# A change to a kernel

A Trainium2 kernel in raw Bass. Each change is traced through the code before it is run; then its result is given, and at the end why.

## The inputs

From the reference program:

~~~python
D_MODEL = 2048
BATCH = 1
SEQ = 256
DEPTH = 2
CHUNK = 64
N_MIXERS = 2
N_A = (DEPTH + N_MIXERS - 1) // N_MIXERS
N_B = DEPTH // N_MIXERS
NORM_EPS = 1e-6
SGU_BLOCK = 128
SGU_WIDTH = 2 * D_MODEL
SGU_GROUPS = 16
SGU_GROUP_DIM = SGU_WIDTH // SGU_GROUPS
MLA_HEADS = 16
Q_LORA_RANK = 448
KV_LORA_RANK = 512
QK_NOPE_DIM = 128
QK_ROPE_DIM = 64
V_HEAD_DIM = 128
MLA_WIDTH = MLA_HEADS * V_HEAD_DIM
ROPE_THETA = 10000.0
Q_BLOCK = 128
DEPTH_2 = 1
HG_HEADS = 8
HG_KDIM = 128
HG_VDIM = 128
HG_QF = HG_HEADS * HG_KDIM
HG_WIDTH = HG_HEADS * HG_VDIM
HG_CHUNK = 64
AT_HEADS = 16
AT_KV_HEADS = 2
AT_HEAD_DIM = 64
AT_GROUP = AT_HEADS // AT_KV_HEADS
AT_WIDTH = AT_HEADS * AT_HEAD_DIM
AT_KV_WIDTH = AT_KV_HEADS * AT_HEAD_DIM
WINDOW = 128
BLOCK = 128
D_FF = 4 * D_MODEL
EPS = 1e-6
SPLIT_SIZES = (HG_QF, HG_QF, HG_WIDTH, HG_WIDTH, AT_WIDTH, AT_KV_WIDTH, AT_KV_WIDTH, D_MODEL, D_MODEL)
D_IN = sum(SPLIT_SIZES)
_drawn_inputs = setup_inputs
def setup_inputs(seed=0):
    out = dict(first_inputs(seed))
    for name, value in second_inputs(seed + 1).items():
        if name != "x":
            out[name + "_2"] = value
    return out
def setup_inputs(seed=0):
    import zlib
    import numpy as np
    out = dict(_drawn_inputs(seed))
    spreads = {}
    factors = {'ada_b': 2.765,
     'sgu_norm_g': 5.411,
     'sgu_b_s': 4.506,
     'mla_q_norm_g': 7.779,
     'mla_kv_norm_g': 3.465,
     'q_norm_2': 3.831,
     'k_norm_2': 5.216,
     'sinks_2': 27.317}
    for name, (base, spread) in spreads.items():
        noise = np.random.default_rng([zlib.crc32(name.encode()), seed]).standard_normal(out[name].shape)
        drawn = base * np.exp(spread * noise) if base else spread * noise
        out[name] = __import__('jax').numpy.asarray(drawn.astype(out[name].dtype))
    for name, factor in factors.items():
        out[name] = (out[name] * factor).astype(out[name].dtype)
    return out
~~~

## The kernel

This version passes the check below. Parts that the changes do not touch are left out, as marked.

~~~python
from contextlib import ExitStack, contextmanager
import concourse.bass as bass
import numpy as np
from concourse import mybir
ALU = mybir.AluOpType
ACT = mybir.ActivationFunctionType
F32 = mybir.dt.float32
F32R = mybir.dt.float32r
BF16 = mybir.dt.bfloat16
U32 = mybir.dt.uint32
AX = mybir.AxisListType.X
P = 128
T = 2
S = 256
# ... lines 15 to 81 left out
HEADS_C = 2 * HEADS_W
def slot_chunks(h):
    group_ends = h % 4 == 3
    q = [("q", h + 1)]
    if h == HEADS - 1:
        return [("z", 2 * h + 1)]
    if group_ends:
        g = h // 4 + 1
        return [("k", 2 * g), ("k", 2 * g + 1)] + q + [("z", 2 * h + 1), ("v", 2 * g), ("v", 2 * g + 1), ("z", 2 * h + 2)]
    return q + [("z", 2 * h + 1), ("z", 2 * h + 2)]
def head_chunks():
    chunks = [("k", 0), ("k", 1), ("v", 0), ("v", 1), ("q", 0), ("z", 0)]
    for h in range(HEADS):
        chunks += slot_chunks(h)
    return chunks
PIECES = ((0, 0), (0, 1), (1, 0), (1, 1), (0, 2), (1, 2), (0, 3), (1, 3))
PAIRS = tuple((t, p) for t in range(2) for p in range(4)) + tuple((t, p) for p in range(4, 8) for t in range(2))
TILE_PAIRS = tuple((t, p) for t in range(2) for p in range(8))
def turned_place(k):
    return k + 8 if k < 8 else k - 4 if k < 12 else k - 12
def raw_of(chunk):
    g = chunk // 2
    if g < FIRST:
        j = g % PHASE_W
        return ADA_HEAD + g // PHASE_W * (PHASE_W + PHASE_A) + j + (min(j, PHASE_A) if g < FIRST - PHASE_W else (j + 1) // 3)
    if g < U_FIRST:
        return ADA_HEAD + PHASES * PHASE_A - 4 + g + (g - FIRST) // 2
    if g < U_LAST:
        return ADA_HEAD + PHASES * PHASE_A - 4 + g + (U_FIRST - FIRST) // 2 + (g - U_FIRST) // 4 * 3 + max(g % 4 - 1, 0)
    return ADA_HEAD + PHASES * PHASE_A + g + (min(g, MIXED) - FIRST) // 2 + min(max(g - HEADS_W, 0), 32) // 2 + (g == MIXED - 1)
def build(nc, d, out):
    ctx = ExitStack()
    with ctx:
        def sb(name, shape, dt=F32):
            return ctx.enter_context(nc.sbuf_tensor(name, shape, dt))
        def sem(name):
            return ctx.enter_context(nc.semaphore(name))
        cst = sb("cst", [P, C_END])
        va, vb = sb("va", [P, A_ROWS]), sb("vb", [P, B_ROWS])
        mod = sb("mod", [P, 2, 48])
        cond = sb("cond", [P, KT])
        hscale = sb("hscale", [P, KT])
        gpost = sb("gpost", [P, KT])
        ones = sb("ones", [P, 1])
        rows = sb("rows", [P, 272])
        ss, var, sd, rstd = (sb(k, [P, T]) for k in ("ss", "var", "sd", "rstd"))
        bss = sb("bss", [P, T, 4])
        xss = sb("xss", [P, T, 4])
        early = sb("early", [P, 1])
        cnt = sb("cnt", [P, T, 8, 6])
        agg, nmr = sb("agg", [P, 2 * T]), sb("nmr", [P, T])
        tick = sb("tick", [P, RAWS + 1])
        a_hi = ctx.enter_context(nc.sbuf_tensor("a_hi", [P, KT, S], F32R, align_bytes=2 * CW))
        a_lo = ctx.enter_context(nc.sbuf_tensor("a_lo", [P, KT, S], F32R, align_bytes=2 * CW))
        hi = ctx.enter_context(nc.sbuf_tensor("hi", [P, CHUNKS, CW], F32R, align_bytes=2 * CW))
        lo = ctx.enter_context(nc.sbuf_tensor("lo", [P, CHUNKS, CW], F32R, align_bytes=2 * CW))
        x = sb("x", [P, T, D])
        v = sb("v", [P, T, W2])
        y = sb("y", [P, T, D])
        raw = sb("raw", [P, RAWS, 2 * CW])
        stage = sb("stage", [P, T, NB])
        tf = sb("tf", [P, 2, NB])
        acc, acc_s, acc_b = sb("acc", [P, NB]), sb("acc_s", [P, NB]), sb("acc_b", [P, NB])
        with nc.sbuf_tensor("ws", [P, 16, P], F32) as ws, nc.sbuf_tensor("wt", [P, 16, P], F32) as wt, \
                nc.sbuf_tensor("gain", [P, W2], F32) as gain:
            xt = gain[:, :].rearrange("p (k s) -> p k s", k=KT)
        with ExitStack() as over:
            def ov(name, shape):
                return over.enter_context(nc.sbuf_tensor(name, shape, F32))
            qt_all = ov("qt_all", [P, 8, S])
            kt_all = ov("kt_all", [P, 2, S])
            v_at = ov("v_at", [P, T, P])
            qt_cur = ov("qt_cur", [P, S])
            swa_s = ov("swa_s", [P, 384])
            swa_pt = ov("swa_pt", [P, 384])
            h_qf = ov("h_qf", [P, 2, T, P])
            h_k, h_g, h_v, h_gate = (ov(k, [P, T, P]) for k in ("h_k", "h_g", "h_v", "h_gate"))
            h_junk = over.enter_context(nc.sbuf_tensor("h_junk", [P, T, P], BF16))
            h_cum = ov("h_cum", [P, S])
            h_e = ov("h_e", [P, 4, S])
# ... lines 162 to 168 stand in the diff
        h_q, h_f, kdup = h_qf[:, 0, :, :], h_qf[:, 1, :, :], h_qf
        oml, lb = tf[:, :, :].rearrange("p a b -> p (a b)"), stage[:, :, :].rearrange("p a b -> p (a b)")
        h_d = acc[:, :].rearrange("p (a b) -> p a b", a=2)
        grow = v[:, 0, 0:D]
        block_junk = tf[:, :, :].rearrange("p a b -> p (a b)").bitcast(BF16)
        vflat = v[:, :, :].rearrange("p t n -> p (t n)")
        tile_junk = acc_b[:, :].bitcast(BF16)
        gated_junk = acc_s[:, :].bitcast(BF16)
        turned_x = tf[:, :, :].rearrange("p a (b e s) -> p (a b) e s", b=2, e=2)
        junk = stage[:, :, :].rearrange("p t n -> p (t n)").bitcast(BF16)
        m_qn, m_t, m_kr, m_qr = (y[:, 0, k * S:(k + 1) * S] for k in range(4))
        m_v = y[:, 0, 4 * S:8 * S].rearrange("p (t c) -> p t c", t=T)
        m_kn = y[:, 1, 4 * S:8 * S]
        m_s, m_pt = y[:, 1, 0:384], y[:, 1, 384:768]
        m_max, m_sum, m_rec = y[:, 1, 768:770], y[:, 1, 770:772], y[:, 1, 772:774]
        m_t2 = tf[:, 0, 0:S]
        ident = cst[:, C_ID:C_ID + P]
        tri = cst[:, C_TRI:C_TRI + P]
        ps = ctx.enter_context(nc.psum_tensor("ps", [P, 8, NB], F32))
        landed = [sem(f"raw_landed{k}") for k in range(RAWS)]
        raw_free, hi_ready, lo_ready, chunk_used = (sem(k) for k in ("raw_free", "hi_ready", "lo_ready", "chunk_used"))
        acc_free, stage_free = sem("acc_free"), sem("stage_free")
        small_landed, x_landed, gain_landed, rows_landed = (sem(k) for k in ("small_landed", "x_landed", "gain_landed", "rows_landed"))
        set_up = sem("set_up")
        vec_turned, vec_kept, cond_ready = sem("vec_turned"), sem("vec_kept"), sem("cond_ready")
        ada_acc, ada_summed, ada_kept = sem("ada_acc"), sem("ada_summed"), sem("ada_kept")
        t_turned, t_kept, t_hi, t_lo = (sem(k) for k in ("t_turned", "t_kept", "t_hi", "t_lo"))
        n_ss, n_var, n_sd, n_rstd, n_out = (sem(k) for k in ("n_ss", "n_var", "n_sd", "n_rstd", "n_out"))
        v_ready, ln_done, sp_turned, sp_kept, sp_mixed, vm_act, vm_vec = (sem(k) for k in ("v_ready", "ln_done", "sp_turned", "sp_kept", "sp_mixed", "vm_act", "vm_vec"))
        gain_cols, gate_rows, x_updated = sem("gain_cols"), sem("gate_rows"), sem("x_updated")
        dv_step, po_step = sem("dv_step"), sem("po_step")
        c_ready, kr_kept = sem("c_ready"), sem("kr_kept")
        m_qn_kept, m_kn_kept, m_v_kept, m_roped, m_scored, m_maxed, m_exped, m_turned, m_ptk, m_pv, m_rcp, m_out = (
            sem(k) for k in ("m_qn_kept", "m_kn_kept", "m_v_kept", "m_roped", "m_scored", "m_maxed", "m_exped", "m_turned", "m_ptk", "m_pv", "m_rcp", "m_out"))
        y_ready = sem("y_ready")
        q_cur, w_scored, w_maxed, w_exped, w_turned, w_ptk, w_pv, w_rcp, w_out = (
            sem(k) for k in ("q_cur", "w_scored", "w_maxed", "w_exped", "w_turned", "w_ptk", "w_pv", "w_rcp", "w_out"))
        h_in, h_fg, h_log, h_turned, h_cumk, h_diff, h_exp, h_prod, h_amm, h_am, h_ktk, h_upd, h_st, h_om, h_sq, h_v1, h_sd1, h_done = (
            sem(f"h_{k}") for k in ("in", "fg", "log", "turned", "cumk", "diff", "exp", "prod", "amm", "am", "ktk", "upd", "st", "om", "sq", "v1", "sd1", "done"))
        q_ss, q_sd, q_normed, q_turned, q_kept = (sem(k) for k in ("q_ss", "q_sd", "q_normed", "q_turned", "q_kept"))
        stored, ws_landed, ln_scaled = sem("stored"), sem("ws_landed"), sem("ln_scaled")
        vu_done = sem("vu_done")
        block_sq, gate_kept, y_gated = sem("block_sq"), sem("gate_kept"), sem("y_gated")
        half_done, x_done = sem("half_done"), sem("x_done")
        xt_kept, rounded, scales, centred = sem("xt_kept"), sem("rounded"), sem("scales"), sem("centred")
        lb_diff, lb_exp, h_gn, h_kf = (sem(k) for k in ("lb_diff", "lb_exp", "h_gn", "h_kf"))
        wt_zero, h_a_zero = sem("wt_zero"), sem("h_a_zero")
        lb_ready = sem("lb_ready")
        block = ctx.enter_context(nc.Block())
        def kslab(w, r, col, width=NB, kts=4):
            return w.rearrange("(k p) n -> p k n", p=P)[:, kts * r:kts * (r + 1), bass.ds(col, width)]
        def load(sp, n, *parts):
            k = n.raw.base % RAWS
            sp.wait_ge(raw_free, n.raw.at(1))
            for place, source, adds in parts:
                sp.dma_start(place(raw[:, k, :]), source).then_inc(landed[k], adds)
            n.raw.base += 1
        def whole(kts=4, width=NB):
            return lambda s: s[:, 0:kts * width].rearrange("p (k n) -> p k n", k=kts)
        def sp_block(sp, n, w, col, k0=0, slabs=4, ada=None, half=0):
            for g in range(slabs):
                load(sp, n, (whole(), kslab(w, k0 + g, col), LAND))
                if ada is not None and g % 2:
                    load(sp, n, (whole(), kslab(ada[0], 2 * half + g // 2, ada[1]), LAND))
        def sp_pairs(sp, n, w, col, n_turns, k0=0, slabs=4, ada=None):
            per = 8 * slabs // 4 + (4 if ada is not None else 0)
            with turns(sp, n, n_turns, raw=per) as i:
                for b in range(2):
                    a = None if ada is None else (ada[0], i * NB + ada[1])
                    sp_block(sp, n, w, i * (2 * NB) + (col + b * NB), k0, slabs, a, b)
        @block.sync
        def _(sp):
            n = Counts()
            sp.wait_ge(set_up, 2)
            sp.dma_start(cst[:, :], d["constants"]).then_inc(small_landed, 16)
            ra, rb = tf[:, 0, 0:P], tf[:, 0, P:2 * P]
            small = [
                (ra[A_C:A_C + 16], d["c"].rearrange("a (r q) -> (a r) q", q=P)),
                (ra[A_PRE:A_PRE + 32], d["pre_g"].rearrange("a (r q) -> (a r) q", q=P)),
                (ra[A_POST:A_POST + 32], d["post_g"].rearrange("a (r q) -> (a r) q", q=P)),
# ... lines 249 to 499 left out
        def _(act):
# ... lines 501 to 766 left out
            def mixed_turn(half, i, first=False, last=False):
                for e in range(2):
                    act_steps(act, n, 2)
                    act.wait_ge(w_maxed, n.swa.at(1))
                    for t in range(T):
                        c0, c1 = (0, P) if t == 0 else (P, 3 * P)
                        nc.scalar.activation(swa_s[:, c0:c1], swa_s[:, c0:c1], ACT.Exp, bias=w_nm[:, t:t + 1],
                                             accum_out=w_sum[:, t:t + 1]).then_inc(w_exped, 1)
                    nc.scalar.activation(w_es[:, :], w_nm[:, :], ACT.Exp,
# ... lines 776 to 779 left out
                    for t in range(T):
                        nc.scalar.activation(y[:, t, bass.ds(i * P + (1024 + half * 512 + e * 64), 64)],
                                             ps[:, 6, t * 64:(t + 1) * 64], ACT.Copy, scale=w_rec[:, t:t + 1]).then_inc(w_out, 1)
# ... lines 783 to 896 left out
        def then(dve, n, ins):
            ins.then_inc(dv_step, 1)
            n.dv.base += 1
            dve.wait_ge(dv_step, n.dv.at())
# ... lines 901 to 927 left out
        def dve_steps(dve, n, k, last=False, ada=False):
            for s in range(k):
                if not last or s < k - AHEAD:
                    lo_next(dve, n)
                if ada and n.chunk.base % 4 == 0:
                    ada_sum(dve, n, n.chunk.base // 4 % 4)
                n.chunk.base += 1
# ... lines 935 to 944 left out
        def blocks_norm(dve, n):
            n.bsq.base += 8
            dve.wait_ge(block_sq, 2 + n.bsq.base)
            then(dve, n, nc.vector.tensor_reduce(ss[:, :], bss[:, :, :], AX, ALU.add))
# ... lines 949 to 1008 left out
        def layer_in(dve, n, layer):
            then(dve, n, nc.vector.scalar_tensor_tensor(
# ... lines 1011 to 1019 left out
        def dve_tile_ss(dve, n, t, squares):
            then(dve, n, nc.vector.tensor_reduce(ss[:, t:t + 1], squares[:, t:t + 1, :], AX, ALU.add))
# ... lines 1022 to 1066 left out
        def _(dve):
# ... lines 1068 to 1087 left out
            def modulated(p):
# ... lines 1089 to 1091 left out
                then(dve, n, nc.vector.tensor_tensor(mod[:, 0, c4], mod[:, 0, c4], vb[:, B_ADA + 16 + 4 * p:B_ADA + 20 + 4 * p], ALU.add))
# ... lines 1093 to 1118 left out
            for p in range(PHASES):
                for j in range(PHASE_W):
# ... lines 1121 to 1134 left out
                    if p == 3 and j == 9:
# ... lines 1136 to 1138 left out
                        then(dve, n, ins)
# ... lines 1140 to 1181 left out
            then(dve, n, nc.vector.tensor_tensor(mod[:, 0, 32:48], mod[:, 0, 32:48], vb[:, B_ADA + 32:B_ADA + 48], ALU.add))
# ... lines 1183 to 1198 left out
            then(dve, n, nc.vector.tensor_tensor(mod[:, 1, 0:32], mod[:, 1, 0:32], vb[:, B_ADA + 48:B_ADA + 80], ALU.add))
# ... lines 1200 to 1267 left out
            def rotate(bank, c0, to, signal):
                nc.vector.tensor_tensor(m_t[0:64], ps[0:64, bank, c0:c0 + S], cst[0:64, C_ROPE:C_ROPE + S], ALU.mult)
                then(dve, n, nc.vector.tensor_tensor(m_t2[0:64], ps[64:128, bank, c0:c0 + S], cst[64:128, C_ROPE:C_ROPE + S], ALU.mult))
                nc.vector.tensor_tensor(to, m_t[0:64], m_t2[0:64], ALU.add).then_inc(signal, 1)
            def masked(h):
                dve.wait_ge(m_scored, h + 1)
                then(dve, n, nc.vector.scalar_tensor_tensor(out=m_s, in0=ps[:, 6, 0:384], scalar=MLA_SCALE,
                     in1=cst[:, C_MASK:C_MASK + 384], op0=ALU.mult, op1=ALU.add))
                nc.vector.tensor_reduce(m_t[:, 0:1], m_s[:, 0:P], AX, ALU.max)
                then(dve, n, nc.vector.tensor_reduce(m_t[:, 1:2], m_s[:, P:3 * P], AX, ALU.max))
# ... lines 1278 to 1342 left out
            then(dve, n, nc.vector.tensor_tensor(mod[:, 1, 32:48], mod[:, 1, 32:48], vb[:, B_ADA + 80:B_ADA + 96], ALU.add))
# ... lines 1344 to 1353 left out
            then(dve, n, nc.vector.tensor_scalar(rows[:, 128:192], rows[:, 128:192], 0.125, None, ALU.mult))
# ... lines 1355 to 1357 left out
            for k in range(4):
                piece = slice(k * S, (k + 1) * S)
                then(dve, n, nc.vector.reciprocal(lb[:, piece], oml[:, piece]))
                dve_steps(dve, n, 1)
            then(dve, n, nc.vector.tensor_tensor(oml, oml, lb, ALU.mult))
            dve_steps(dve, n, 1)
            then(dve, n, nc.vector.tensor_tensor(lb, oml, oml, ALU.subtract))
# ... lines 1365 to 1383 left out
            n.bsq.base += 1
            dve.wait_ge(block_sq, 2 + n.bsq.base)
            dve_tile_rstd(dve, n, 0)
            normal = lambda t, *blocks: [dve_x_normal(dve, t, b) for b in blocks]
            pairs = lambda *which: [dve_pair(dve, n, i, *TILE_PAIRS[i], None) for i in which]
            normal(0, 0, 1)
            dve_tile_ss(dve, n, 1, bss)
            normal(0, 2, 3)
            dve_tile_gated(dve, 1, banks, 1)
            dve_tile_rstd(dve, n, 1)
            dve_x_update(dve, 1, 0)
            dve_x_update(dve, 1, 1)
            pairs(0, 1)
            dve_x_update(dve, 1, 2)
            dve.wait_ge(acc_free, n.acc.base + 6)
            dve_x_update(dve, 1, 3)
            dve_steps(dve, n, 1)
            pairs(2, 3)
            n.acc.base += 2
            n.sq.base += 4
            dve.wait_ge(n_ss, n.sq.base)
            dve_tile_ss(dve, n, 1, xss)
            dve_tile_rstd(dve, n, 1)
            normal(1, 0, 1)
            dve_steps(dve, n, 1)
            pairs(4, 5)
            normal(1, 2, 3)
            dve_steps(dve, n, 1)
            pairs(6, 7, 8, 9, 10, 11, 12, 13)
            dve_steps(dve, n, 1)
            pairs(14, 15)
            dve_steps(dve, n, 2)
            def head_squares(k, evicted=None):
                h0, h1 = QK_HEADS[k]
                dve.wait_ge(acc_free, n.acc.base + 4 if evicted is None else evicted)
                sq = v[:, :, W2 - NB:W2 - NB + 64 * (h1 - h0)]
                then(dve, n, nc.vector.tensor_tensor(sq, y[:, :, 64 * h0:64 * h1], y[:, :, 64 * h0:64 * h1], ALU.mult))
                for t in range(T):
                    ins = nc.vector.tensor_reduce(nrm[:, 0, t, h0:h1], sq[:, t, :].rearrange("p (h c) -> p h c", c=64), AX, ALU.add)
                then(dve, n, ins)
                nc.vector.tensor_scalar(nrm[:, 0, :, h0:h1], nrm[:, 0, :, h0:h1], 1.0 / 64, EPS, ALU.mult, ALU.add).then_inc(q_ss, 1)
            def head_norms(k):
                h0, h1 = QK_HEADS[k]
                dve.wait_ge(q_sd, k + 1)
                then(dve, n, nc.vector.reciprocal(nrm[:, 2, :, h0:h1], nrm[:, 1, :, h0:h1]))
                for t in range(T):
                    yh = y[:, t, 64 * h0:64 * h1].rearrange("p (h c) -> p h c", c=64)
                    ins = nc.vector.tensor_tensor(yh, yh, nrm[:, 2, t, h0:h1].unsqueeze(2).broadcast_to([P, h1 - h0, 64]), ALU.mult)
                then(dve, n, ins)
                for t in range(T):
                    yh = y[:, t, 64 * h0:64 * h1].rearrange("p (h c) -> p h c", c=64)
                    if k:
                        ins = nc.vector.tensor_tensor(yh, yh, rows[:, 128:192].unsqueeze(1).broadcast_to([P, 8, 64]), ALU.mult)
                    else:
                        for e in range(2):
                            nc.vector.tensor_tensor(kdup[:, t, :, e * 64:(e + 1) * 64], yh,
                                                    rows[:, 192:256].unsqueeze(1).broadcast_to([P, 2, 64]), ALU.mult)
                        ins = nc.vector.tensor_copy(v_at[:, t, :], y[:, t, 1152:1280])
                ins.then_inc(q_normed, 1)
            def heads_kept(first, last):
                for g in range(first, last):
                    dve.wait_ge(q_turned, g + 1)
                    to = qt_all[:, 2 * g - 2:2 * g, :] if g else kt_all[:, :, :]
                    nc.vector.tensor_copy(to, ps[:, 4 + (g if g < 3 else 2 + g % 2), :].rearrange("p (k s) -> p k s", k=2)).then_inc(q_kept, 1)
            n.acc.base += 2
            dve_steps(dve, n, 2)
            head_squares(0)
            dve_steps(dve, n, 2)
            head_norms(0)
            dve_steps(dve, n, 2)
            dve_steps(dve, n, 2)
            n.acc.base += 2
            dve_steps(dve, n, 2)
            head_squares(1)
            dve_steps(dve, n, 2)
            head_norms(1)
            dve_steps(dve, n, 3)
            heads_kept(0, 3)
            dve_steps(dve, n, 1)
            n.acc.base += 2
# ... lines 1464 to 1479 stand in the diff
                    dve.wait_ge(w_turned, n.swa.at(1))
                    nc.vector.tensor_copy(swa_pt[:, :], ps[:, 5, 0:384]).then_inc(w_ptk, 1)
                    dve_steps(dve, n, 1)
                    n.swa.base += 1
                n.acc.base += 2
                if first:
                    head_squares(2, queries)
                dve_steps(dve, n, 2)
                dve.wait_ge(h_cumk, n.hg.at(1))
                cum = h_cum[:, :].rearrange("p (c s) -> p c s", s=64)
                for k, at in ((0, 31), (1, 63)):
                    ins = nc.vector.tensor_tensor(h_d[:, k, :].rearrange("p (c s) -> p c s", s=64), cum,
                                                  cum[:, :, at:at + 1].broadcast_to([P, 4, 64]), ALU.subtract)
                ins.then_inc(h_diff, 1)
                dve.wait_ge(h_exp, 4 * n.hg.at(1))
                qt, kt = ps[:, 4, 0:S], ps[:, 4, S:2 * S]
                nc.vector.tensor_tensor(h_e[:, 0, :], h_e[:, 0, :], qt, ALU.mult)
                nc.vector.tensor_tensor(h_e[:, 1, :], h_e[:, 1, :], kt, ALU.mult)
                nc.vector.tensor_tensor(h_cum[:, :], h_e[:, 2, :], qt, ALU.mult)
                nc.vector.tensor_tensor(h_e[:, 3, :], h_e[:, 3, :], kt, ALU.mult).then_inc(h_prod, 1)
                dve_steps(dve, n, 3)
                dve.wait_ge(h_amm, n.hg.at(1))
                nc.vector.memset(tick[:, RAWS:RAWS + 1], 0.0)
                for t in range(T):
                    ins = nc.vector.copy_predicated(h_a[:, t, :], tri.bitcast(U32), ps[:, 6, t * P:(t + 1) * P])
                ins.then_inc(h_am, 1)
                dve.wait_ge(h_upd, n.hg.at(1))
                then(dve, n, nc.vector.tensor_copy(h_s[:, 0, :], ps[:, 7, 256:384]))
                then(dve, n, nc.vector.scalar_tensor_tensor(out=h_s[:, 1, :], in0=h_s[:, 0, :], scalar=h_e[:, 2, 127:128],
                     in1=ps[:, 6, 256:384], op0=ALU.mult, op1=ALU.add))
                nc.vector.scalar_tensor_tensor(out=h_s[:, 2, :], in0=h_s[:, 1, :], scalar=h_e[:, 2, 191:192],
                                               in1=ps[:, 7, 384:512], op0=ALU.mult, op1=ALU.add).then_inc(h_st, 1)
                dve_steps(dve, n, 2)
                dve.wait_ge(h_sq, 2 * n.hg.at(1))
                nc.vector.tensor_scalar(h_n[:, 0, :], h_n[:, 0, :], 1.0 / P, EPS, ALU.mult, ALU.add).then_inc(h_v1, 1)
                dve.wait_ge(h_sd1, n.hg.at(1))
                then(dve, n, nc.vector.reciprocal(h_n[:, 2, :], h_n[:, 1, :]))
                dve.wait_ge(h_gn, n.hg.at(1))
                for t in range(T):
                    ins = nc.vector.scalar_tensor_tensor(out=y[:, t, bass.ds(i * P + half * 512, P)], in0=ps[:, 5, t * P:(t + 1) * P],
                                                         scalar=h_n[:, 2, t:t + 1], in1=h_gate[:, t, :], op0=ALU.mult, op1=ALU.mult)
                ins.then_inc(h_done, 1)
                n.hg.base += 1
                if first:
                    head_norms(2)
                if last:
                    for g in range(4):
                        dve_split(dve, n, 1, b_hi[:, 2 * g:2 * g + 2, :], b_lo[:, 2 * g:2 * g + 2, :], bank0=4 + g // 2 * 2)
                dve_steps(dve, n, 1)
                n.acc.base += 2
            mixed_turn(0, 0, first=True)
            with turns(dve, n, 3, raw=8, chunk=16, acc=4, swa=2, hg=1, dv=9) as i:
                mixed_turn(0, i + 1)
            heads_kept(3, 5)
            with turns(dve, n, 3, raw=8, chunk=16, acc=4, swa=2, hg=1, dv=9) as i:
                mixed_turn(1, i)
            mixed_turn(1, 3, last=True)
            attended = lambda g: dve_split(dve, n, 1, b_hi[:, 2 * g:2 * g + 2, :], b_lo[:, 2 * g:2 * g + 2, :], bank0=4 + (g - 4) // 2 * 2)
            mixed = lambda g: dve_split(dve, n, 1, a_hi[:, 2 * g:2 * g + 2, :], a_lo[:, 2 * g:2 * g + 2, :])
            gained = lambda g: dve_split(dve, n, 1, b_hi[:, 2 * g:2 * g + 2, :], b_lo[:, 2 * g:2 * g + 2, :],
                                         scale=lambda k: va[:, A_FFN + 2 * g + k:A_FFN + 2 * g + k + 1])
            for b in range(4):
                if b:
                    dve_steps(dve, n, 5)
                    mixed(2 * b - 2)
                    dve_steps(dve, n, 2)
                    mixed(2 * b - 1)
                    dve_steps(dve, n, 1)
                else:
                    for g in range(4):
                        attended(4 + g)
                        dve_steps(dve, n, 1)
                    dve_steps(dve, n, 4)
            for b in range(4):
                if b:
                    dve_steps(dve, n, 3)
                    gained(2 * b - 2)
                    dve_steps(dve, n, 3)
                    gained(2 * b - 1)
                    dve_steps(dve, n, 2)
# ... lines 1560 to 1840 left out
        def _(pe):
# ... lines 1842 to 2088 left out
            def mixed_turn(half, last=False):
# ... lines 2090 to 2095 left out
                def w_turn():
                    pe.wait_ge(w_exped, 3 * n.swa.at(1))
                    for k in range(3):
                        ins = nc.tensor.transpose(ps[:, 5, k * P:(k + 1) * P], swa_s[:, k * P:(k + 1) * P], ident)
# ... lines 2100 to 2217 left out
~~~

## The check

Each version is built for the chip and then run in the instruction-level simulator with its race detector on. The run must end, and the outputs must be finite and agree with the reference within bounds. A version can fail by a data race, a semaphore race, a deadlock, NaN or inf, wrong values, a read of memory that it has not written, or a refusal by the build. The simulator fills memory that was never written with NaN and refuses most reads of bytes that still belong to an earlier tile.

## Change 1, to the kernel above

~~~diff
--- before.py
+++ after.py
@@ -162,7 +162,7 @@
             h_a, h_kt = ov("h_a", [P, T, P]), ov("h_kt", [P, T, P])
             h_s = ov("h_s", [P, 3, P])
             nrm = ov("nrm", [P, 3, T, 18])
-            w_nm, w_sum, w_es, w_rec = (ov(k, [P, T]) for k in ("w_nm", "w_sum", "w_es", "w_rec"))
+            w_nm, w_sum, w_es, w_rec, w_max = (ov(k, [P, T]) for k in ("w_nm", "w_sum", "w_es", "w_rec", "w_max"))
             h_n = ov("h_n", [P, 3, T])
         b_hi = ctx.enter_context(nc.sbuf_tensor("b_hi", [P, KT, S], F32R, align_bytes=2 * CW))
         b_lo = ctx.enter_context(nc.sbuf_tensor("b_lo", [P, KT, S], F32R, align_bytes=2 * CW))
@@ -1464,16 +1464,17 @@
             queries = n.acc.base + 4
             def mixed_turn(half, i, first=False, last=False):
                 for e in range(2):
-                    dve_steps(dve, n, 1)
+                    if e == 0:
+                        dve_steps(dve, n, 1)
                     slope = cst[:, bass.ds(i * 2 + (C_SLOPE + 8 * half + e), 1)]
                     sink = rows[:, bass.ds(i * 2 + (256 + 8 * half + e), 1)]
                     dve.wait_ge(w_scored, n.swa.at(2))
                     then(dve, n, nc.vector.scalar_tensor_tensor(out=swa_s[:, :], in0=cst[:, C_DIST:C_DIST + 384], scalar=slope,
                          in1=ps[:, 4, 0:384], op0=ALU.mult, op1=ALU.add))
-                    nc.vector.tensor_reduce(w_rec[:, 0:1], swa_s[:, 0:P], AX, ALU.max)
-                    then(dve, n, nc.vector.tensor_reduce(w_rec[:, 1:2], swa_s[:, P:3 * P], AX, ALU.max))
-                    nc.vector.tensor_scalar(w_nm[:, :], w_rec[:, :], sink, -1.0, ALU.max, ALU.mult).then_inc(w_maxed, 1)
-                    dve_steps(dve, n, 2)
+                    nc.vector.tensor_reduce(w_max[:, 0:1], swa_s[:, 0:P], AX, ALU.max)
+                    then(dve, n, nc.vector.tensor_reduce(w_max[:, 1:2], swa_s[:, P:3 * P], AX, ALU.max))
+                    nc.vector.tensor_scalar(w_nm[:, :], w_max[:, :], sink, -1.0, ALU.max, ALU.mult).then_inc(w_maxed, 1)
+                    dve_steps(dve, n, 2 + e)
                     dve.wait_ge(w_exped, 3 * n.swa.at(1))
                     then(dve, n, nc.vector.tensor_tensor(w_sum[:, :], w_sum[:, :], w_es[:, :], ALU.add))
                     nc.vector.reciprocal(w_rec[:, :], w_sum[:, :]).then_inc(w_rcp, 1)
~~~

### Trace

1. The diff, in order:
 - Hunk 1 adds `w_max`, a [P, 2] F32 tensor in the `over` group, after `w_rec` and before `h_n`.
 - Hunk 2, the Vector engine's `mixed_turn`: the leading `dve_steps(dve, n, 1)` now runs only for e = 0.
 - The two `tensor_reduce` maxima write `w_max` instead of `w_rec`, and the `tensor_scalar` that makes `w_nm` reads `w_max`.
 - `dve_steps(dve, n, 2)` after `w_maxed` becomes `2 + e`.
 - Semaphores around these lines: `w_scored`, `w_maxed`, `w_exped`, `w_rcp`, `dv_step`, and those inside `lo_next`. Bank 4 of `ps` is read nearby.

2. Space and placement. `w_max` takes 8 bytes per partition. The `over` stack closes before `b_hi` and `b_lo` are allocated, so they appear to reuse that range. The `over` tensors come to: 8192 + 2048 + 1024 + 1024 + 1536 + 1536 = 15360 up to `swa_pt`; 2048 for `h_qf`; 4096 for the four `h_` tensors; 512; 1024; 4096; 2048; 1536; 432 for `nrm`; then 32 and 24. That is 31208 bytes, and 31216 after the change. `ws`, `wt` and `gain` need 8192 + 8192 + 16384 = 32768 if W2 is 4096, and `b_hi` plus `b_lo` need 32768. The group stays below both, so the peak does not move. Only `h_n` shifts.

3. Does the shared range turn the new bytes into another tensor's live data? `w_max` lies near byte 30.7K of the group, beside `w_nm` and `w_rec`, in the range of the upper half of `b_lo`. It is written and read only in `mixed_turn`. The split under `last` writes `b_lo[:, 0:8, :]`, the lower 8 KiB. The upper half is written by `attended(4 + g)`, after every turn. The last reader of `w_max` is a Vector instruction far earlier in the same strict FIFO, with a `then` wait after it. `h_n` keeps its own lifetime at the new address; its last Vector read comes before `h_done`. No new overlap arises.

4. Who writes `w_max` before its read? `tensor_reduce(w_max[:, 0:1], ...)` writes column 0. `then(... tensor_reduce(w_max[:, 1:2], ...))` writes column 1 and waits on `dv_step`. Then `tensor_scalar(w_nm, w_max, sink, -1.0)` reads both. Column 0 has no wait of its own, but a whole instruction stands behind it and the engine then waits for that later one to complete. Ordinary [P, 1] outputs and a [P, 2] input in SBUF are legal operands. Both columns are written each time.

5. Is the next head's write into `w_max` ordered after this read? The `tensor_scalar` increments `w_maxed`. ScalarE waits `w_maxed` at `n.swa.at(1)`, then raises `w_exped`, and the Vector engine waits `w_exped` at `3 * n.swa.at(1)`. The read has completed before the next head starts.

6. `w_rec` now has one writer, `reciprocal(w_rec, w_sum)`. ScalarE reads it as `scale=w_rec[:, t:t + 1]` in the two `w_out` activations. Could the reciprocal for e = 1 overwrite it while e = 0's output is still reading? The reciprocal stands after `wait_ge(w_exped, 3 * n.swa.at(1))`. Those exps are issued on ScalarE after the previous head's `w_out` activations, and the Trainium skill's PSUM page calls that queue strict FIFO. The third exp increment of head e = 1 therefore follows the earlier reads. The old early write of `w_rec` by the maxima, which came before that wait, is gone. The rename removes an access that an earlier arrival might have exposed.

7. Earlier arrival of the first score instruction for e = 1: it overwrites `swa_s`, which TensorE transposes for e = 0. The Vector engine has already waited `w_turned` at `n.swa.at(1)` before copying bank 5. It also waited `w_exped`, so the exps that read and wrote `swa_s` are done. `w_nm` was read by the same exps, `w_es` included as the third count. These waits all precede the dropped step, and none of them went with it, as far as the printed lines show.

8. Could the removed step carry a wait that ordered bank 4? The read `ps[:, 4, 0:384]` still follows `wait_ge(w_scored, n.swa.at(2))`, which is the producer's signal. Writers of bank 4 after scoring sit on TensorE, in part left out. They must wait for some signal raised after this read (`w_maxed`, `w_exped` or later), and moving the chunk step behind `w_maxed` leaves that order as it was.

9. Step counts. Before: head 0 takes 1 + 2 + 1 and head 1 takes 1 + 2 + 1, then 2 + 3 + 2 + 1, total 16. After: 1 + 2 + 1, then 0 + 3 + 1, then 8, total 16. This matches `chunk=16` in `turns`. `then` calls: three per head, and three in the second part (two on `h_s`, one reciprocal), giving 9 and matching `dv=9`. `swa` advances 2. The first turn's `head_squares` and `head_norms` are outside the loop and unchanged. No count drifts over the six looped turns or the last turn.

10. Deadlock. At the `w_scored` wait of head 1, the Vector engine has done 4 steps of the turn instead of 5. Can TensorE need the fifth before it scores head 1? `dve_steps` under `last` skips `lo_next` for `s >= k - AHEAD`, so the Vector engine runs AHEAD chunks beyond its step count. TensorE would stall only if it consumed more than 4 + AHEAD chunks before scoring head 1. AHEAD and the TensorE order are left out. The wait value `n.swa.at(2)` against `at(1)` elsewhere is also explained only by left-out lines. By symmetry, head 0's score is awaited after 1 step and head 1's now after 4, a spacing of 3 against 4.

11. The other side: three steps now stand between `w_maxed` and the `w_exped` wait. Before the `w_exped` wait the cumulative count is 4 + 3 = 7, and it was 5 + 2 = 7. Any `lo_next` wait on ScalarE's hi chunks or on freed slots reaches the same ceiling there, while `w_maxed` has been raised earlier, so ScalarE is released sooner. Only the shortage of one chunk at the `w_scored` wait remains, and no printed line makes it a cycle.

12. Weighing. Values are unchanged, since the same maxima reach `w_nm`. The counts agree and the initialisation of `w_max` is complete. The riskiest new access is the score of head 1 issued one step sooner. It is closed for memory by the `w_exped` and `w_turned` waits, and `w_rec` by the rename with ScalarE's FIFO. The remaining risk is a hang on the lookahead, in unprinted lines. The forecast is a pass.

Verdict before the run: it passes the check (chance of passing: 81 in 100).

### Result

The version passed the check. It also gave the right result on a Trainium2 chip.

## Why change 1 passed

A near version failed with a data race:

~~~text
RaceCondition: Single-core race (core 0)
READ(w_rec) without proper synchronization with prior op WRITE(w_rec) which is DVE instruction #1534, but this READ is only synchronized with DVE instructions through #1531.
Prior Instruction I-8830 : DVE TensorReduce wait:S[dv_step]>=468 out=[dt.float32@w_rec_set:[[2, 128], [1, 1]]] in=[dt.float32@swa_s_set:[[384, 128], [1, 128]]] op=AluOpType.max axis=AxisListType.X 
Current Instruction I-4154 : ACT Activation wait:S[w_rcp]>=1 out=[dt.float32@y_set+1024:[[4096, 128], [1, 64]]] in=[dt.float32@ps_set+3072:[[4096, 128], [1, 64]], 0, dt.float32@w_rec_set:[[2, 128], [1, 1]], 0] func=ActivationFunctionType.Copy  update:S[w_out]++1
~~~

From that version to this one:

~~~diff
--- before.py
+++ after.py
@@ -163,5 +163,5 @@
             h_s = ov("h_s", [P, 3, P])
             nrm = ov("nrm", [P, 3, T, 18])
-            w_nm, w_sum, w_es, w_rec = (ov(k, [P, T]) for k in ("w_nm", "w_sum", "w_es", "w_rec"))
+            w_nm, w_sum, w_es, w_rec, w_max = (ov(k, [P, T]) for k in ("w_nm", "w_sum", "w_es", "w_rec", "w_max"))
             h_n = ov("h_n", [P, 3, T])
         b_hi = ctx.enter_context(nc.sbuf_tensor("b_hi", [P, KT, S], F32R, align_bytes=2 * CW))
@@ -1472,7 +1472,7 @@
                     then(dve, n, nc.vector.scalar_tensor_tensor(out=swa_s[:, :], in0=cst[:, C_DIST:C_DIST + 384], scalar=slope,
                          in1=ps[:, 4, 0:384], op0=ALU.mult, op1=ALU.add))
-                    nc.vector.tensor_reduce(w_rec[:, 0:1], swa_s[:, 0:P], AX, ALU.max)
-                    then(dve, n, nc.vector.tensor_reduce(w_rec[:, 1:2], swa_s[:, P:3 * P], AX, ALU.max))
-                    nc.vector.tensor_scalar(w_nm[:, :], w_rec[:, :], sink, -1.0, ALU.max, ALU.mult).then_inc(w_maxed, 1)
+                    nc.vector.tensor_reduce(w_max[:, 0:1], swa_s[:, 0:P], AX, ALU.max)
+                    then(dve, n, nc.vector.tensor_reduce(w_max[:, 1:2], swa_s[:, P:3 * P], AX, ALU.max))
+                    nc.vector.tensor_scalar(w_nm[:, :], w_max[:, :], sink, -1.0, ALU.max, ALU.mult).then_inc(w_maxed, 1)
                     dve_steps(dve, n, 2 + e)
                     dve.wait_ge(w_exped, 3 * n.swa.at(1))
~~~

The riskiest place is the scratch for head e = 1's maxima. With the leading `dve_steps(dve, n, 1)` gone for e = 1, the Vector engine reaches them sooner. Its printed waits by then (`w_exped`, `w_turned`, `w_scored`) do not say that ScalarE has finished head 0's two output activations, which read `scale=w_rec[:, t:t + 1]`.

The near version put the maxima into `w_rec`. Its message names that pair: DVE #1534, a TensorReduce max into column 0 of `w_rec`, against the Activation behind `w_rcp>=1` that reads column 0. That Activation was synchronized only through #1531, and nothing kept the reduce behind it.

Here the maxima go to `w_max`, which only the Vector engine reads, and `w_rec` has one writer, `nc.vector.reciprocal(w_rec[:, :], w_sum[:, :])`. That writer follows `dve.wait_ge(w_exped, 3 * n.swa.at(1))`. ScalarE issues this head's exps after the previous head's output activations in a strict FIFO, as the Trainium skill's PSUM page says. The old readers are therefore past before the write.

The deciding rule comes from the code and the message: a buffer may be rewritten only after a wait that covers its last reader on another engine. The kernel before the change also wrote maxima to `w_rec`; the removed step's `lo_next` likely protected it there, but its body is left out.

The trace in hindsight. The forecast was right. Step 6 decided it: it asked whether `w_rec` could be rewritten under the previous head's outputs, closed that with the `w_exped` wait and ScalarE's FIFO, and saw that the early write by the maxima was gone. The near run confirms that hazard.

Step 3 is false in a detail: "near byte 30.7K of the group". The tensors before `w_max` sum to 31184 bytes by step 2's own terms, and the overlap with the upper half of `b_lo` still holds.

Steps 8 and 10 rested on left-out TensorE lines, `AHEAD` and the body of `lo_next`. The passing simulator run settles the hang doubt and the bank 4 order for the checker, and the chip run gave the right result.

To carry over. When a step that may carry a cross-engine wait is moved or dropped, check every buffer that the following instructions overwrite against its last reader on another engine. A scratch buffer that doubles as that engine's operand needs a remaining wait that covers the read, or a separate buffer.
